# A change to a kernel

A Trainium2 kernel in raw Bass. Each change is traced through the code before it is run; then its result is given, and at the end why.

## The inputs

From the reference program:

~~~python
D_MODEL = 1024
BATCH = 1
SEQ = 128
DEPTH = 1
DEC_BATCH = 1
DEC_SEQ = 1024
PAST_LEN = 128
GRID_W = 64
H_A = 8
DK_A = 128
DV_A = 128
D_QK = H_A * DK_A
D_VA = H_A * DV_A
CHUNK = 64
CONV_K = 4
CONV_PAD_L = 2
D_B = 1024
NB_B = 8
BW_B = D_B // NB_B
LRU_C = 8.0
EPS = 1e-6
OFF_QKV = 2 * D_QK + D_VA
OFF_ZA = OFF_QKV + D_VA
OFF_XB = OFF_ZA + D_B
OFF_ZB = OFF_XB + D_B
IN_COLS = OFF_ZB + 4 * H_A
kernel_name = 'hybrid_gdn_rglru_prefix_diffusion_step'
~~~

The reference program's inputs, by name, type and shape:

~~~text
x_prompt: float32 [1, 128, 1024]
x_sample: float32 [1, 1024, 1024]
state_a_fwd: float32 [1, 1, 8, 128, 128]
state_a_bwd: float32 [1, 1, 8, 128, 128]
state_b_fwd: float32 [1, 1, 1024]
state_b_bwd: float32 [1, 1, 1024]
c: float32 [1, 1024]
c_ctx: float32 [1024]
norm_w: float32 [1, 1024]
w_mod: float32 [1, 1024, 3072]
b_mod: float32 [1, 3072]
w_in: float32 [1, 1024, 6176]
conv_a_w: float32 [1, 4, 3072]
conv_a_b: float32 [1, 3072]
a_log_fwd: float32 [1, 8]
dt_bias_fwd: float32 [1, 8]
a_log_bwd: float32 [1, 8]
dt_bias_bwd: float32 [1, 8]
onorm_a_w: float32 [1, 128]
conv_b_w: float32 [1, 4, 1024]
conv_b_b: float32 [1, 1024]
lru_wa_fwd: float32 [1, 8, 128, 128]
lru_ba_fwd: float32 [1, 1024]
lru_wx_fwd: float32 [1, 8, 128, 128]
lru_bx_fwd: float32 [1, 1024]
lru_lambda_fwd: float32 [1, 1024]
lru_wa_bwd: float32 [1, 8, 128, 128]
lru_ba_bwd: float32 [1, 1024]
lru_wx_bwd: float32 [1, 8, 128, 128]
lru_bx_bwd: float32 [1, 1024]
lru_lambda_bwd: float32 [1, 1024]
w_proj_a: float32 [1, 1024, 1024]
w_proj_b: float32 [1, 1024, 1024]
w_gate: float32 [1, 1024, 2048]
b_gate: float32 [1, 2048]
w_out: float32 [1, 1024, 1024]
final_norm_w: float32 [1024]
~~~

## The kernel

This version passes the check below. Parts that the changes do not touch are left out, as marked.

~~~python
from contextlib import ExitStack
import concourse.bass as bass
import numpy as np
from concourse import mybir
F32 = mybir.dt.float32
F32R = mybir.dt.float32r
ALU = mybir.AluOpType
ACT = mybir.ActivationFunctionType
AX = mybir.AxisListType
P = 128
D = 1024
KT = D // P
# ... lines 13 to 17 left out
NG = NT // TG
GW = TG * P
DIRS = 2
# ... lines 21 to 24 left out
TAPS, PAD_L = 4, 2
GAP = TAPS - 1
# ... lines 27 to 70 left out
def split_product(pe, out, hi, lo, rhi, rlo, k, last, stop=True):
    pe.matmul(out, hi, rhi, start=(k == 0), stop=False)
    pe.matmul(out, hi, rlo, start=False, stop=False)
    return pe.matmul(out, lo, rhi, start=False, stop=(last and stop))
# ... lines 75 to 84 left out
def front_stage(nc, R, A, oa, rows, decay_rows, gate_rows):
    with ExitStack() as ctx:
# ... lines 87 to 139 left out
        dtb, alog, ea = (sb(n, [P, DIRS, H]) for n in ("dt_bias", "a_log", "exp_a_log"))
        lu, lw, ll, lr = (sb(n, [P, DIRS * H]) for n in ("lam_u", "lam_w", "lam_l", "lam_r"))
        state = sb("d_state", [P, DIRS, P])
        state0 = sb("d_state0", [P, DIRS, P])
        vnu = sb("d_vnu", [P, DIRS, P])
        vk = sb("d_vk", [P, DIRS, P])
        vn = sb("d_vn", [P, DIRS, P])
        ssk = sb("d_ssk", [P, NT])
        ssk4 = sb("d_ssk4", [P, NT])
        rinv = sb("d_rinv", [P, NT])
        root = sb("d_root", [P, NT])
        ncol = sb("d_nc", [P, DIRS, NT])
        nrest = sb("d_nc_rest", [P, DIRS, NT])
        ssq = sb("d_ssq", [P, 2, NT])
        sso = sb("d_sso", [P, NT])
        osum = sb("d_osum", [P, NT])
        ro = sb("d_ro", [P, NT])
        half = sb("d_half", [P, 2, NT])
        bank = [ctx.enter_context(nc.psum_tensor(f"db{i}", [P, 512], F32)) for i in range(8)]
        kacc = kq[:, 0:NT, :]
        cc = kq[:, NT:NI, :].rearrange("p t c -> p (t c)")
        batch = qg[:, :, :, :].rearrange("p d t c -> p (d t c)")
        amat, xmat, tmp = batch[:, 0:BB], batch[:, BB:2 * BB], batch[:, 2 * BB:2 * BB + 2 * P]
        row = (rows[:, 0, :], rows[:, 1, :], row2[:, :])
        row_of = lambda h, c: row[2 if h == H - 1 and c == 3 else (h + (2, 0, 1, 2)[c]) % 3]
        spans = lambda g: ((PAD_L, 0, CTX), (PAD_L + LAT0, CTX, GW)) if g == 0 else ((PAD_L + GAP + g * GW, 0, GW),)
        NF = NG + 1
        vinv = lambda d, t: (w1, w2)[d][:, d * NT + t, :]
        einv = lambda d, t: (w2, w1)[d][:, d * NT + t, :]
        rc = (slice(0, 3 * B), slice(B, P))
        S = {n: sem("d_" + n) for n in (
            "w_in", "w_hi", "w_lo",  "proj_mm", "proj_out", "clear", "taps", "tap0", "silu_t", "silu", "sq_q", "ssq_mm", "ssq",
            "kt", "ssk", "kn", "ssk4", "nc", "root", "kk", "u", "bf", "bb", "bin", "uz", "x_set", "sol", "t1", "t2",
            "w1d", "w1p", "w2c", "w2p", "w_lod", "tz", "vt_mm", "vt", "kq_mm", "kqt", "mt", "mt_out", "it", "it_out", "eg_in",
            "qg", "gr_in", "dsel", "dexp", "st_in", "p1", "vnu", "p2", "vk", "vn", "p3", "st", "st0", "st_store", "ov",
            "consts_in", "rows_in", "small_in", "rows_zero", "c_in", "c_t", "c_done", "sil_c_t", "silu_c", "ident_in", "wm0", "wm1",
            "wm2", "wm3", "x0", "x1", "x2", "rows_t", "par_done", "mod_k", "mod_row", "mod_t", "mod", "x_sq", "x_ms", "x_rstd", "x_n", "x_t",
            "x_e", "wg_hi", "wg_lo", "h_f", "h_hi", "h_lo", "g_mm", "g_row", "g_t", "g_copy", "act_exp", "dve_w", "act_ln",
            "act_th", "gates_raw", "beta", "cum_mm", "cum_exp", "dec_t", "dec_copy", "dec_out", "gl_in0", "gl_in1", "gl_in2", "gl_mm",
            "gl_copy", "gl_bias", "gl_row", "gl_out", "o0", "osq", "osum", "ro", "kacc", "z_t", "z2", "ot", "fin", "oa_store", "own")}
        ctx.callback(nc.all_engine_barrier)
        ctx.callback(lambda: nc.clear_and_free_semaphores(sems))
        block = ctx.enter_context(nc.Block())
        w_in = A["w_in"][0].rearrange("(k p) n -> p k n", p=P)
        conv_a = A["conv_a_w"][0].rearrange("a (r p) -> (a r) p", p=P)
        row1 = lambda name: A[name][0].rearrange("(r p) -> r p", p=P)
        bcast = lambda name: A[name].broadcast_to([P, H])
        sources = [
            (0, 0, conv_a, 96), (0, 96, row1("conv_a_b"), 24), (0, 120, row1("norm_w"), KT),
            (1, 0, A["conv_b_w"][0].rearrange("a (r p) -> (a r) p", p=P), 32), (1, 32, row1("conv_b_b"), 8),
            (1, 40, row1("lru_ba_fwd"), 8), (1, 48, row1("lru_bx_fwd"), 8),
            (1, 56, row1("lru_ba_bwd"), 8), (1, 64, row1("lru_bx_bwd"), 8),
            (1, 72, row1("lru_lambda_fwd"), 8), (1, 80, row1("lru_lambda_bwd"), 8),
            (1, 88, row1("b_gate"), 16), (1, 104, row1("onorm_a_w"), 1),
            (2, 0, A["c_ctx"].rearrange("(r p) -> r p", p=P), 8), (2, 8, row1("c"), 8),
            (2, 16, A["state_b_fwd"][0, 0].rearrange("(r p) -> r p", p=P), 8),
            (2, 24, A["state_b_bwd"][0, 0].rearrange("(r p) -> r p", p=P), 8),
            (2, 32, row1("b_mod")[0:2 * KT, :], 2 * KT),
        ]
        small = [(dtb[:, 0, :], bcast("dt_bias_fwd")), (dtb[:, 1, :], bcast("dt_bias_bwd")),
                 (alog[:, 0, :], bcast("a_log_fwd")), (alog[:, 1, :], bcast("a_log_bwd")),
                 (wg, A["w_in"][0, :, 6 * D:6 * D + 4 * H].rearrange("(k p) n -> p k n", p=P))]
        consts = [(tri, A["consts"][:, 0:M_ID * P]), (ones_, A["consts"][:, M_ONE * P:NM * P])]
        NW, NX = 4, 3
        B_SHIFT, B_SCALE = PC + 32, PC + 40
        order = lambda h, s: 3 * h + ((0, 2, 1)[s] if h == 0 else s)
        QKV = (1, 2, 0)
        PRE, PERW = 3, 4
        NBLK = PRE + PERW * (H - 1) + 3
        STEPS = NT
        block_of = lambda h, c: PRE + PERW * h + (c if h < H - 1 or c < 2 else 2)
        column_of = [D, 0, 2 * D]
        for h_ in range(H):
            column_of += ([c * D + (h_ + 1) * P for c in QKV] if h_ < H - 1 else [4 * D, 5 * D]) + [3 * D + h_ * P]
        def low_done(eng, j):
            h, c = divmod(j - PRE, PERW)
            if j < PRE or c < 2 or j == 0:
                eng.wait_ge(S["w_lo"], j + 1 if j < PRE else PRE + 2 * h + c + 1)
            else:
                eng.wait_ge(S["w_lod"], 2 * h + c - 1)
        def step_tile(s, d):
            return s if (s == 0 or d == 0) else NT - s
# ... lines 222 to 228 stand in the diff
                if j:
                    low_done(sp, j - 1)
                sp.dma_start(wst[:, :, :], w_in[:, :, column_of[j]:column_of[j] + P]).then_inc(S["w_in"], 16)
            def decay_in(h):
                for d in range(DIRS):
                    src = decay_rows[GR_NEGCUM * DIRS + d, h * NT:(h + 1) * NT, :].rearrange("t p -> (t p)").unsqueeze(0)
                    sp.dma_start(dt[:, d * NT:(d + 1) * NT, :].rearrange("p t c -> p (t c)"),
                                 src.broadcast_to([P, NT * P])).then_inc(S["gr_in"], 16)
            def state_in(h):
                if h:
                    sp.wait_ge(S["ov"], h * STEPS * DIRS)
                for d, name in enumerate(("state_a_fwd", "state_a_bwd")):
                    sp.dma_start(state[:, d, :], A[name][0, 0, h]).then_inc(S["st_in"], 16)
            def store_branch(h):
                sp.wait_ge(S["fin"], (h + 1) * NF)
                sp.dma_start(oa[h * P:(h + 1) * P, :], cc).then_inc(S["oa_store"], 16)
            def x_load(t):
                src = A["x_prompt"][0] if t == 0 else A["x_sample"][0, (t - 1) * P:t * P, :]
                if t >= NX:
                    sp.wait_ge(S["x_n"], t - NX + 1)
                sp.dma_start(x[t % NX], src).then_inc(S[f"x{t % NX}"], 16)
            def mod_load(n):
                if n >= NW:
                    sp.wait_ge(S["mod_k"], n - NW + 1)
                sp.dma_start(wmod[n % NW], A["w_mod"][0, n // 2 * P:(n // 2 + 1) * P, n % 2 * D:(n % 2 + 1) * D]
                             ).then_inc(S[f"wm{n % NW}"], 16)
            for a, src in enumerate((A["c_ctx"], A["c"][0])):
                sp.dma_start(crow[a * KT:(a + 1) * KT, :], src.rearrange("(k p) -> k p", p=P)).then_inc(S["c_in"], 16)
            x_load(0)
            x_load(1)
            sp.wait_ge(S["rows_zero"], 1)
            for t in range(NT):
                if t < KT:
                    mod_load(2 * t)
                    mod_load(2 * t + 1)
                if t + 2 < NT:
                    x_load(t + 2)
                if t in (1, 2):
                    for c, r, src, n in sources[(t - 1) * 9:t * 9]:
                        sp.dma_start(rows_in_[r:r + n, c, :], src).then_inc(S["rows_in"], 16)
                elif t == 3:
                    for dst, src in small:
                        sp.dma_start(dst, src).then_inc(S["small_in"], 16)
                elif t == 4:
                    load(0)
                elif t == 5:
                    for dst, src in consts:
                        sp.dma_start(dst, src).then_inc(S["consts_in"], 16)
                elif t == 7:
                    load(1)
            load(2)
            load(3)
            sp.wait_ge(S["dec_copy"], 1)
            sp.dma_start(decay_rows.rearrange("a r p -> r a p"), dec_rows).then_inc(S["dec_out"], 16)
            sp.wait_ge(S["dec_out"], 16)
            decay_in(0)
            def gate_rows_in(ks):
                for k in ks:
                    if k == 0:
                        sp.wait_ge(S["taps"], 3 * H)
                    elif k == 1:
                        sp.wait_ge(S["vt_mm"], H * NG)
                    elif k == 2:
                        sp.wait_ge(S["z2"], H - 1)
                    else:
                        sp.wait_ge(S["gl_mm"], k - NL + 1)
                    sp.dma_start(wlast[k % NL], A["w_mod"][0, k * P:(k + 1) * P, 2 * D:3 * D]
                                 ).then_inc(S[f"gl_in{k % NL}"], 16)
            for h in range(H):
                last = h == H - 1
                state_in(h)
                load(block_of(h, 1))
                if not last:
                    load(block_of(h, 2))
                if last:
                    gate_rows_in((0, 1))
                    load(block_of(h, 3))
                    gate_rows_in((2,))
                    store_branch(h - 1)
                    gate_rows_in(range(3, KT))
# ... lines 309 to 315 left out
                if not last:
                    sp.wait_ge(S["kqt"], (h + 1) * NG * DIRS)
# ... lines 318 to 325 left out
                if not last:
# ... lines 327 to 338 left out
        def _(pool):
# ... lines 340 to 386 left out
            for h in range(H):
                last = h == H - 1
# ... lines 389 to 416 left out
                if not last:
# ... lines 418 to 424 left out
        def _(act):
# ... lines 426 to 467 left out
            def first_tap(h, s):
# ... lines 469 to 473 left out
                elif s == 1:
                    act.wait_ge(S["vt_mm"], h * NG)
                elif s == 2:
# ... lines 477 to 479 left out
            def silu_tanh(h, s):
                act.wait_ge(S["taps"], order(h, s) + 1)
                if order(h, s):
                    act.wait_ge(S["silu"], order(h, s))
# ... lines 484 to 487 left out
            def square_q(h):
                act.wait_ge(S["silu"], order(h, 2) + 1)
# ... lines 490 to 579 left out
            for h in range(H):
                last = h == H - 1
# ... lines 582 to 618 left out
                if not last:
# ... lines 620 to 623 left out
                if not last:
# ... lines 625 to 634 left out
                def rows_out(d):
                    for g in range(NG):
                        n = d * NG + g
                        act.wait_ge(S["mt"], h * 2 * NG + n + 1)
                        act.activation(umat[:, d * NT + TG * g:d * NT + TG * (g + 1), rc[d]],
                                       mt_bank(n)[:, 0:TG * 3 * B].rearrange("p (t c) -> p t c", c=3 * B), ACT.Copy
                                       ).then_inc(S["mt_out"], 1)
# ... lines 642 to 646 left out
                def back_out(level, d):
                    width = level * B
                    dst = (w1, w2)[d]
                    prow = (3 - level) * B if d == 0 else (level - 1) * B
                    irow = prow if d == 0 else level * B
                    col = (4 - level) * B if d == 0 else 0
                    parts = ((0, NT),) if level == 1 else ((0, 5), (5, NT))
                    for p, (t0, t1) in enumerate(parts):
                        act.wait_ge(S["it"], h * 10 + (0, 2, 6)[level - 1] + d * len(parts) + p + 1)
                        act.activation(dst[irow:irow + B, d * NT + t0:d * NT + t1, col:col + width],
                                       back_bank(level, d, p)[prow:prow + B, 0:(t1 - t0) * width].rearrange(
# ... lines 658 to 660 left out
                if not last:
# ... lines 662 to 667 left out
                if not last:
                    high(block_of(h + 1, 0))
                for s in range(STEPS):
# ... lines 671 to 688 left out
                    if not last:
# ... lines 690 to 693 left out
                        elif s == 1:
                            silu_tanh(h + 1, 1)
                        elif s == 5:
                            silu_tanh(h + 1, 2)
                        elif s == 7:
# ... lines 699 to 701 left out
                    elif s == STEPS - 1:
# ... lines 703 to 707 left out
        def _(pe):
# ... lines 709 to 797 left out
                    mm = pe.matmul(bank[2 + n][:, d * HT:(d + 1) * HT], pair[d],
                                   gam[:, d].rearrange("p h t -> p (h t)"), start=True, stop=True)
                mm.then_inc(S["cum_mm"], 1)
            project(2, 0)
            pe.wait_ge(S["cum_exp"], 2)
            for a, kind in enumerate((G_NEGCUM, G_EXPCUM)):
                for d in range(DIRS):
                    mm = pe.transpose(bank[1][0:HT, (2 * a + d) * P:(2 * a + d + 1) * P],
                                      R.gates[:, kind, d].rearrange("p h t -> p (h t)"), ident)
            mm.then_inc(S["dec_t"], 1)
            project(2, 1)
            project(2, 2)
            pe.wait_ge(S["cum_exp"], 4)
            for h in range(H):
                last = h == H - 1
                key = lambda t: k2[:, h % 2, tile_at(t):tile_at(t) + P]
                query = lambda t: q2[:, tile_at(t):tile_at(t) + P]
                value = lambda t: v2[:, tile_at(t):tile_at(t) + P]
                pe.wait_ge(S["sq_q"], h + 1)
                for t in range(NT):
                    mm = pe.matmul(bank[5][:, t:t + 1], cb_[:, tile_at(t):tile_at(t) + P], ones, start=True, stop=True)
                mm.then_inc(S["ssq_mm"], 1)
                for g in range(NG):
                    turned(bank[2 + g], key, g).then_inc(S["kt"], 1)
                def gram(g, at):
                    for t in range(TG * g, TG * (g + 1)):
                        mm = pe.matmul(at[:, t % TG * P:(t % TG + 1) * P], key(t), key(t), start=True, stop=True)
                    mm.then_inc(S["kk"], 1)
                pe.wait_ge(S["ssq"], h + 1)
                gram(0, bank[5])
                project(block_of(h, 0), 0)
                pe.wait_ge(S["kn"], h * NG + 1)
                gram(1, bank[2])
                pe.wait_ge(S["kn"], h * NG + 2)
                gram(2, bank[3])
                pe.wait_ge(S["kn"], h * NG + 3)
                if h == 0:
                    pe.wait_ge(S["silu"], 3)
                turned(bank[4], value, 0).then_inc(S["vt_mm"], 1)
                project(block_of(h, 0), 1)
                pe.wait_ge(S["u"], h * 2 * NG + 2)
                turned(bank[5], value, 1).then_inc(S["vt_mm"], 1)
                pe.wait_ge(S["u"], h * 2 * NG + 4)
                turned(bank[2], value, 2).then_inc(S["vt_mm"], 1)
                project(block_of(h, 0), 2)
                if h:
                    pe.wait_ge(S["u"], h * 2 * NG + 6)
                    for g, b in enumerate((3, 0, 1)):
                        branch_turned(h - 1, g, bank[b])
                for g, b in enumerate((4, 5, 2)):
                    pe.wait_ge(S["vt"], h * NG + g + 1)
                    for t in range(TG * g, TG * (g + 1)):
                        mm = pe.matmul(bank[b][:, t % TG * P:(t % TG + 1) * P], key(t), query(t), start=True, stop=True)
                    mm.then_inc(S["kq_mm"], 1)
                for g in range(NG):
                    project(block_of(h, 1), g)
                if not last:
                    for g in range(NG):
                        project(block_of(h, 2), g)
                else:
                    pe.wait_ge(S["proj_out"], block_of(h, 3) * NG)
                    for k in range(KT):
                        pe.wait_ge(S[f"gl_in{k % NL}"], 16 * (k // NL + 1))
                        for n in range(2):
                            mm = pe.matmul(bank[6 + n][0:2, :], sc[:, :, k], wlast[k % NL][:, n * 512:(n + 1) * 512],
                                           start=(k == 0), stop=(k == KT - 1))
                        mm.then_inc(S["gl_mm"], 1)
                if not last:
                    project(block_of(h, 3), 0, range(0, 4))
                pe.wait_ge(S["uz"], (h + 1) * Q)
                if h:
                    pe.wait_ge(S["fin"], h * NF)
                for n in range(2 * NG):
                    d, g = divmod(n, NG)
                    if n == 0:
                        pe.wait_ge(S["w2c"], h * 4 + 2)
                        pe.wait_ge(S["w2p"], h * 4 + 2)
                    elif n == NG:
                        if last:
                            pe.wait_ge(S["gl_row"], 2)
# ... lines 878 to 884 stand in the diff
                    mm.then_inc(S["mt"], 1)
                def back(level, d):
                    width = level * B
                    col = (4 - level) * B if d == 0 else 0
                    parts = ((0, NT),) if level == 1 else ((0, 5), (5, NT))
                    for p, (t0, t1) in enumerate(parts):
                        for t in range(t0, t1):
                            mm = pe.matmul(back_bank(level, d, p)[0:3 * B, (t - t0) * width:(t - t0 + 1) * width],
                                           umat[:, d * NT + t, rc[d]], vinv(d, t)[:, col:col + width],
                                           start=True, stop=True)
                        mm.then_inc(S["it"], 1)
                project(block_of(h, 3), 0, range(6, KT))
                pe.wait_ge(S["mt_out"], h * 2 * NG + NG)
                back(1, 0)
                pe.wait_ge(S["mt_out"], h * 2 * NG + 2 * NG)
                pe.wait_ge(S["w2c"], h * 4 + 4)
# ... lines 901 to 906 stand in the diff
                back(2, 1)
                project(block_of(h, 3), 1, range(2, 3))
                pe.wait_ge(S["it_out"], h * 10 + 4)
                back(3, 0)
# ... lines 911 to 917 stand in the diff
                        project(block_of(h, 3), g, (k,))
                def outputs(s):
                    for d in range(DIRS):
                        t = step_tile(s, d)
                        pe.wait_ge(S["vn"], (h * STEPS + s) * DIRS + d + 1)
                        at = bank[0][:, 0:P] if t == 0 else bank[(t - 1) // 4][:, (t - 1) % 4 * P:((t - 1) % 4 + 1) * P]
                        pe.matmul(at, kq[:, d * NT + t, :], vn[:, d, :], start=(s == 0 and d == 0),
                                  stop=(s == 0 and d == 1) or s == STEPS - 1,
                                  skip_group_check=True).then_inc(S["ov"], 1)
                pe.wait_ge(S["it_out"], h * 10 + 10)
                for s in range(STEPS):
                    if s:
                        if s == 1:
                            pe.wait_ge(S["st_in"], (h + 1) * 16 * DIRS)
                            pe.wait_ge(S["st0"], (h + 1) * DIRS)
                        for d in range(DIRS):
                            t = step_tile(s, d)
                            if s > 1:
                                pe.wait_ge(S["st"], (h * (STEPS - 2) + s - 2) * DIRS + d + 1)
                            pe.matmul(bank[2 + 2 * d][:, 0:P], key(t), state[:, d, :], start=True, stop=True
                                      ).then_inc(S["p1"], 1)
                    if s:
                        fill(s)
                    for d in range(DIRS):
                        t = step_tile(s, d)
                        if s:
                            pe.wait_ge(S["vnu"], (h * (STEPS - 1) + s - 1) * DIRS + d + 1)
                            pe.wait_ge(S["vn"], (h * STEPS + s - 1) * DIRS + d + 1)
                        elif d == 0:
                            pe.wait_ge(S["vt"], (h + 1) * NG)
                        pe.matmul(bank[3 + 2 * d][:, 0:P], vinv(d, t), vnu[:, d, :] if s else vt[:, t, :],
                                  start=True, stop=True).then_inc(S["p2"], 1)
                    if s == 0:
                        fill(s)
                    else:
                        if s == 1:
                            pe.wait_ge(S["qg"], (h + 1) * DIRS)
                            pe.wait_ge(S["o0"], h + 1)
                        for d in range(DIRS):
                            t = step_tile(s, d)
                            pe.matmul(bank[(t - 1) // 4][:, (t - 1) % 4 * P:((t - 1) % 4 + 1) * P], qg[:, d, t, :],
                                      state[:, d, :], start=(s == 1), stop=False, skip_group_check=True)
                    if s < STEPS - 1:
                        for d in range(DIRS):
                            t = step_tile(s, d)
                            pe.wait_ge(S["vk"], (h * (STEPS - 1) + s) * DIRS + d + 1)
                            pe.matmul(bank[2 + 2 * d][:, P:2 * P], kn[:, t, :], vk[:, d, :], start=True, stop=True
                                      ).then_inc(S["p3"], 1)
                    outputs(s)
            for g, b in enumerate((3, 0, 1)):
                branch_turned(H - 1, g, bank[b])
        @block.vector
        def _(dve):
            n_own = [0]
            def link(ins):
                n_own[0] += 1
                ins.then_inc(S["own"], 1)
                dve.wait_ge(S["own"], n_own[0])
            def conv(h, s, taps):
                dst, c, src = (k2[:, h % 2, :], v2[:, :], q2[:, :])[s], QKV[s], row_of(h - 1, s)
                par = lambda a: R.par[:, PA_CONV + (a * 3 + c) * H + h:PA_CONV + (a * 3 + c) * H + h + 1]
                j = order(0, s) if h == 0 else block_of(h - 1, s)
                for a in taps:
                    if a == 1 and h:
                        dve.wait_ge(S["tap0"], 3 * (h - 1) + s + 1)
                    if a == 0:
                        dve.wait_ge(S["proj_out"], (j + 1) * NG)
                        ins = dve.tensor_scalar(dst, src[:, 0:CONV], par(0), par(4), ALU.mult, ALU.add)
                    else:
                        ins = dve.scalar_tensor_tensor(out=dst, in0=src[:, a:a + CONV], scalar=par(a),
                                                       in1=dst, op0=ALU.mult, op1=ALU.add)
                    if a < TAPS - 1:
                        link(ins)
                    else:
                        ins.then_inc(S["taps"], 1)
            def silu(h, s):
                dst = (k2[:, h % 2, :], v2[:, :], q2[:, :])[s]
                dve.wait_ge(S["silu_t"], order(h, s) + 1)
                dve.scalar_tensor_tensor(out=dst, in0=cb_[:, :], scalar=1.0, in1=dst, op0=ALU.add,
                                         op1=ALU.mult).then_inc(S["silu"], 1)
# ... lines 998 to 1105 left out
            conv(0, 0, range(TAPS))
            dve.wait_ge(S["dec_t"], 1)
            dve.tensor_copy(dec_rows.rearrange("r a p -> r (a p)"), bank[1][0:HT, :]).then_inc(S["dec_copy"], 1)
            silu(0, 0)
            conv(0, 2, range(TAPS))
# ... lines 1111 to 1114 left out
            silu(0, 2)
            conv(0, 1, range(TAPS))
            for h in range(H):
                last = h == H - 1
# ... lines 1119 to 1130 left out
                                             ).then_inc(S["nc"], 1)
                dve.wait_ge(S["nc"], (h + 1) * DIRS)
                if h == 0:
                    silu(0, 1)
                for g in range(NG):
                    dve.wait_ge(S["kk"], h * NG + g + 1)
                    for d in range(DIRS):
                        if g == 0:
                            dve.wait_ge(S["dexp"], h * NI + (d + 1) * NT)
                        for t in range(TG * g, TG * (g + 1)):
                            ins = dve.scalar_tensor_tensor(out=umat[:, d * NT + t, :],
                                                           in0=bank[(5, 2, 3)[g]][:, t % TG * P:(t % TG + 1) * P],
                                                           scalar=ncol[:, d, t:t + 1], in1=dt[:, d * NT + t, :],
                                                           op0=ALU.mult, op1=ALU.mult)
                        ins.then_inc(S["u"], 1)
                    if h and g == 1:
                        norms(h - 1)
                for d in range(DIRS):
                    ins = dve.tensor_tensor(nrest[:, d, :], ncol[:, d, :], R.gates[:, G_EXPREST, d, h, :], ALU.mult)
                link(ins)
                dve.wait_ge(S["u"], (h + 1) * 2 * NG)
                if h:
                    dve.wait_ge(S["w1p"], h * 2)
                    dve.wait_ge(S["w1d"], h * 2)
                for b in range(Q):
                    bs = slice(b * B, (b + 1) * B)
                    dve.transpose(out=temp[bs, :].rearrange("p (b n) -> p n b", n=B)[:, 0:NT, :],
                                  in_=umat[bs, 0:NT, bs]).then_inc(S["bf"], 1)
                dve.wait_ge(S["bf"], (h + 1) * Q)
                dve.wait_ge(S["bb"], (h + 1) * Q)
                dve.wait_ge(S["tz"], h + 1)
                if h:
                    dve.wait_ge(S["ov"], h * STEPS * DIRS)
                dve.transpose(out=amat, in_=temp[:, :]).then_inc(S["bin"], 1)
                dve.wait_ge(S["bin"], h + 1)
                dve.wait_ge(S["x_set"], 2 * h + 2)
                def solve(k):
                    n, m = B - 1 - k, k + 1
                    prod = tmp[:, 0:n * m].rearrange("p (i c) -> p i c", c=m)
                    low_rows = xmat[:, (k + 1) * B:BB].rearrange("p (i c) -> p i c", c=B)[:, :, 0:m]
                    link(dve.tensor_tensor(prod, amat[:, k * B + k + 1:(k + 1) * B].unsqueeze(2).broadcast_to([P, n, m]),
                                           xmat[:, k * B:k * B + m].unsqueeze(1).broadcast_to([P, n, m]), ALU.mult))
                    link(dve.tensor_tensor(low_rows, low_rows, prod, ALU.add))
                for k in range(B - 1):
                    solve(k)
                    if h and k == 10:
                        z_gate(h - 1)
                    elif not last and k == 12:
                        low(block_of(h, 2))
                    elif h and k in (13, 14, 15):
                        branch_out(h - 1, k - 13)
                    elif k == 26:
                        low(block_of(h, 3))
                dve.transpose(out=amat.rearrange("p (c n) -> p c n", n=B),
                              in_=xmat.rearrange("p (i c) -> p c i", c=B)).then_inc(S["t2"], 1)
                dve.transpose(out=temp[:, :], in_=xmat).then_inc(S["t1"], 1)
                dve.wait_ge(S["t1"], h + 1)
                if last:
                    dve.wait_ge(S["gl_mm"], KT)
                    dve.wait_ge(S["gl_bias"], 16)
                    for n in range(2):
                        ns = slice(n * 512, (n + 1) * 512)
                        dve.tensor_tensor(wlast[0][0:2, ns], bank[6 + n][0:2, :], wlast[1][0:2, ns], ALU.add
                                          ).then_inc(S["gl_row"], 1)
                for b in range(2):
                    bs = slice(b * B, (b + 1) * B)
                    dve.tensor_copy(w1[bs, :, bs], temp[bs, :].rearrange("p (b n) -> p n b", n=B)[:, 0:NI, :]
                                    ).then_inc(S["w1d"], 1)
                if h:
                    dve.wait_ge(S["oa_store"], h * 16)
                for g in range(NG):
                    dve.wait_ge(S["kq_mm"], h * NG + g + 1)
                    for d in range(DIRS):
                        ts = slice(d * NT + TG * g, d * NT + TG * (g + 1))
                        dve.tensor_tensor(kq[:, ts, :], v3(bank[(4, 5, 2)[g]][:, 0:GW]), dt[:, ts, :], ALU.mult
                                          ).then_inc(S["kqt"], 1)
                def scaled_queries(d):
                    dve.wait_ge(S["eg_in"], (h + 1) * DIRS * 16)
                    dve.tensor_tensor(qg[:, d, 1:NT, :].rearrange("p t c -> p (t c)"),
                                      qg[:, d, 1:NT, :].rearrange("p t c -> p (t c)"), q2[:, LAT0:LAT0 + LAT],
# ... lines 1211 to 1220 stand in the diff
                            t = step_tile(s, d)
                            dve.wait_ge(S["p1"], (h * (STEPS - 1) + s - 1) * DIRS + d + 1)
                            dve.scalar_tensor_tensor(out=vnu[:, d, :], in0=bank[2 + 2 * d][:, 0:P],
                                                     scalar=R.column(G_EXPCUM, h, d, t), in1=vt[:, t, :], op0=ALU.mult,
                                                     op1=ALU.add).then_inc(S["vnu"], 1)
                    if s < STEPS - 1:
                        for d in range(DIRS):
                            t = step_tile(s, d)
                            dve.wait_ge(S["p2"], (h * STEPS + s) * DIRS + d + 1)
                            if s:
                                dve.wait_ge(S["p3"], (h * (STEPS - 1) + s - 1) * DIRS + d + 1)
                            dve.tensor_scalar(vk[:, d, :], bank[3 + 2 * d][:, 0:P], nrest[:, d, t:t + 1], None, ALU.mult
                                              ).then_inc(S["vk"], 1)
                        if s:
                            for d in range(DIRS):
                                t = step_tile(s, d)
                                dve.wait_ge(S["p3"], (h * (STEPS - 1) + s) * DIRS + d + 1)
                                dve.scalar_tensor_tensor(out=state[:, d, :], in0=state[:, d, :],
                                                         scalar=R.column(G_EXPALL, h, d, t),
# ... lines 1240 to 1251 stand in the diff
            z_gate(H - 1)
            for g in range(NG):
                branch_out(H - 1, g)
def tail_stage(nc, R, A, oa, ob, gb, gate_rows, rows):
    with ExitStack() as ctx:
        sb = lambda name, shape, dt=F32: ctx.enter_context(nc.sbuf_tensor(name, shape, dt))
        sems = []
        def sem(name):
            sems.append(nc.alloc_semaphore(name))
            return sems[-1]
        mixed = sb("mixed", [P, KT, TOK])
        wst = sb("s_w", [P, 2, KT, P])
        whi = sb("s_w_hi", [P, 2, KT, P], F32R)
        wlo = sb("s_w_lo", [P, 2, KT, P], F32R)
        with nc.sbuf_tensor("l_tg", [P, 4, CONV], F32) as tg:
            pass
        m_in = sb("m_in", [P, 2, TOK])
        hi5, lo5 = sb("o_w_hi5", [P, D], F32R), sb("o_w_lo5", [P, D], F32R)
        sb("l_pad", [P, 4 * CONV - 2 * TOK - 2 * D])
        with ExitStack() as early:
            eb = lambda name, shape: early.enter_context(nc.sbuf_tensor(name, shape, F32))
            a = eb("l_a", [P, DIRS, CONV])
            th = eb("l_th", [P, DIRS, CONV])
            z2 = eb("l_z2", [P, TOK])
            zt = eb("l_zt", [P, TOK])
            xc = eb("l_xc", [P, CONV])
            gst = eb("l_gates", [P, 2, TOK])
            gw = eb("l_gate_w", [P, 4, P])
        NMORE = KT - 3
        whi_more = sb("o_w_hi", [P, NMORE, D], F32R)
        wlo_more = sb("o_w_lo", [P, NMORE, D], F32R)
        sb("o_pad", [P, 2 * DIRS * CONV + 2 * TOK + CONV + 2 * TOK + 4 * P - 2 * NMORE * D])
        nb = R.gates[:, :, :, :, :].rearrange("p a d h t -> p (a d h t)")[0:DIRS * H, 0:P]
        ss = sb("o_ss", [P, 2])
        ms = sb("o_ms", [P, 2])
        rs = sb("o_rs", [P, 2])
        mhalf = sb("o_mhalf", [P, 1])
        bank = [ctx.enter_context(nc.psum_tensor(f"mb{i}", [P, 512], F32)) for i in range(8)]
        raw, zraw = rows[:, 0, :], rows[:, 1, 0:TOK]
        NO = 3
        ost = (rows[:, 0, 0:TOK], rows[:, 1, 0:TOK], m_in[:, 1, :])
        sg = m_in[:, 0, :]
        x = wst[:, :, :, :].rearrange("p a k n -> p a (k n)")
        y, sq, fw = mixed[:, 0:2, 0:D], mixed[:, 2, 0:D], mixed[:, 3, 0:D]
        gate = rows[:, :, 0:D]
        HALF = D // 2
        GN = CONV // NG
        NGATE = 4 * NG
        S = {n: sem("t_" + n) for n in (
            "w_in0", "w_in1", "w_hi", "w_lo", "mm", "gw_in", "gate_mm", "gate_t", "taps", "own", "z_t", "z2", "a", "th", "a2",
            "m", "root", "p", "b", "scan", "states", "out", "store", "nb_t", "nb", "nb_out", "xz_out", "gate", "gb_out0", "gb_out1", "gb_in",
             "o_in0", "o_in1", "o_in2", "o_hi", "o_lo", "tile", "fold", "mix", "mix_hi", "mix_lo",
            "gate_in", "half", "x_in0", "x_in1", "o_mm", "scaled", "y", "ss", "ms", "rs", "fin", "store0", "store1", "g_half")}
        ctx.callback(nc.all_engine_barrier)
        ctx.callback(lambda: nc.clear_and_free_semaphores(sems))
        block = ctx.enter_context(nc.Block())
        w_in = A["w_in"][0].rearrange("(k p) n -> p k n", p=P)
        w_gate = A["w_gate"][0].rearrange("(k p) n -> p k n", p=P)
        w_br = [A[n][0].rearrange("(k p) n -> p k n", p=P) for n in ("w_proj_a", "w_proj_b")]
        gate_w = [A[n][0] for n in ("lru_wa_fwd", "lru_wx_fwd", "lru_wa_bwd", "lru_wx_bwd")]
        blocks, turn_of, n_gate = [], [], 0
        for i in range(H):
            kinds = "xgzg" if i < H - 2 else "xgz" if i == H - 2 else "ggg"
            turn_of.append(len(blocks))
            for kind in kinds:
                if kind == "g":
                    blocks.append(("g", n_gate))
                    n_gate += 1
                else:
                    blocks.append((kind, i + 1))
        turn_of.append(len(blocks))
        FIRST_A = len(blocks)
        FIRST_B = FIRST_A + KT
        blocks += [("a", k) for k in range(KT)] + [("b", k) for k in range(KT)]
        NB = len(blocks)
        stream = list(range(FIRST_B))
        for k in range(KT):
            stream += [FIRST_B + k] + ([NB + k] if k < KT - 2 else [])
        stream += [NB + KT - 2, NB + KT - 1]
        place = {item: j for j, item in enumerate(stream)}
# ... lines 1332 to 1363 left out
        def _(sp):
# ... lines 1365 to 1373 left out
            def branch_in(n):
# ... lines 1375 to 1377 left out
                elif n == 1:
                    sp.wait_ge(S["z2"], H)
                elif n == 2:
# ... lines 1381 to 1397 left out
            for p in range(FIRST_A):
# ... lines 1399 to 1405 left out
                elif p == turn_of[i]:
                    for n in range(2):
                        branch_in(n)
                elif p == FIRST_A - 2:
                    branch_in(2)
                elif p == FIRST_A - 1:
# ... lines 1412 to 1478 left out
        def _(act):
            def high(item):
# ... lines 1481 to 1484 left out
                elif item == NB:
# ... lines 1486 to 1488 left out
                elif item >= NB + KT - 2:
                    act.wait_ge(S["mm"], (item - KT + 1) * NG)
                act.activation(whi_of(item), wst[:, j % 2], ACT.Copy).then_inc(S["w_hi"], 1)
            def evac(p, g):
# ... lines 1493 to 1498 left out
                elif kind == "z":
# ... lines 1500 to 1502 left out
                elif kind == "g":
# ... lines 1504 to 1589 left out
        def _(pe):
# ... lines 1591 to 1597 left out
            def project(p):
# ... lines 1599 to 1601 left out
                for g, ks in groups:
# ... lines 1603 to 1611 left out
                    elif p in (FIRST_A - 1, FIRST_B - 1, NB - 1) and g == NG - 1:
# ... lines 1613 to 1653 left out
        def _(dve):
# ... lines 1655 to 1659 left out
            def convolve(i):
# ... lines 1661 to 1663 left out
                for k in range(1, TAPS):
                    ins = dve.scalar_tensor_tensor(out=xc[:, :], in0=raw[:, k:k + CONV], scalar=par(k, i),
                                                   in1=xc[:, :], op0=ALU.mult, op1=ALU.add)
                    if k < TAPS - 1:
# ... lines 1668 to 1810 left out
~~~

## The check

Each version is built for the chip and then run in the instruction-level simulator with its race detector on. The run must end, and the outputs must be finite and agree with the reference within bounds. A version can fail by a data race, a semaphore race, a deadlock, NaN or inf, wrong values, a read of memory that it has not written, or a refusal by the build. The simulator fills memory that was never written with NaN and refuses most reads of bytes that still belong to an earlier tile.

## Change 1, to the kernel above

~~~diff
--- before.py
+++ after.py
@@ -222,7 +222,7 @@
         def back_bank(level, d, p):
             return bank[d if level == 1 else (2 + 2 * d + p if level == 2 else 2 * d + p)]
         def mt_bank(n):
-            return bank[(0, 1, 3, 2, 4, 5)[n]]
+            return bank[(0, 1, 3)[n % NG]]
         @block.sync
         def _(sp):
             def load(j):
@@ -878,7 +878,8 @@
                         project(block_of(h, 3), 0, range(0 if last else 4, 6))
                         pe.wait_ge(S["w1p"], (h + 1) * 2)
                         pe.wait_ge(S["w1d"], (h + 1) * 2)
-                        pe.wait_ge(S["kqt"], (h + 1) * NG * DIRS)
+                    if n >= NG:
+                        pe.wait_ge(S["mt_out"], h * 2 * NG + n - NG + 1)
                     for t in range(TG * g, TG * (g + 1)):
                         mm = pe.matmul(mt_bank(n)[:, t % TG * 3 * B:(t % TG + 1) * 3 * B], umat[:, d * NT + t, :],
                                        einv(d, t)[:, rc[d]], start=True, stop=True)
@@ -901,6 +902,7 @@
                 pe.wait_ge(S["w2p"], h * 4 + 4)
                 back(1, 1)
                 project(block_of(h, 3), 1, range(0, 2))
+                pe.wait_ge(S["kqt"], (h + 1) * NG * DIRS)
                 pe.wait_ge(S["it_out"], h * 10 + 1)
                 back(2, 0)
                 pe.wait_ge(S["it_out"], h * 10 + 2)
@@ -911,7 +913,7 @@
                 pe.wait_ge(S["it_out"], h * 10 + 6)
                 back(3, 1)
                 units = [(g, k) for g in range(1, NG) for k in range(KT)][3:]
-                per_step = (1, 2, 0, 2, 2, 2, 2, 2, 0) if not last else (1, 2, 1, 2, 1, 2, 1, 2, 1)
+                per_step = (1, 2, 2, 2, 2, 1, 2, 1, 0) if not last else (1, 2, 1, 2, 1, 2, 1, 2, 1)
                 def fill(s):
                     first = sum(per_step[:s])
                     for g, k in units[first:first + per_step[s]]:
@@ -1211,10 +1213,10 @@
                                       ALU.mult).then_inc(S["qg"], 1)
                 if not last:
                     conv(h + 1, 0, range(1, TAPS))
+                    conv(h + 1, 1, range(1, TAPS))
+                    silu(h + 1, 0)
                 for d in range(DIRS):
                     scaled_queries(d)
-                if not last:
-                    conv(h + 1, 1, range(1, TAPS))
                 for s in range(STEPS):
                     if s:
                         for d in range(DIRS):
@@ -1240,12 +1242,10 @@
                                                          in1=bank[2 + 2 * d][:, P:2 * P], op0=ALU.mult, op1=ALU.add
                                                          ).then_inc(S["st"], 1)
                     if not last:
-                        if s == 0:
-                            silu(h + 1, 0)
-                        elif s == 2:
+                        if s == 2:
                             silu(h + 1, 1)
-                        elif s in (3, 4, 5):
-                            conv(h + 1, 2, (s - 2,))
+                        elif s in (1, 3, 4):
+                            conv(h + 1, 2, ((1, 3, 4).index(s) + 1,))
                         elif s == 6:
                             silu(h + 1, 2)
             norms(H - 1)
~~~

### Trace

1. Hunks in order.
 - `mt_bank`: banks for n = 0..5 go from 0,1,3,2,4,5 to 0,1,3,0,1,3. It is used by PE (the writer) and by ACT's `rows_out` (the reader).
 - PE `mt` loop: the `kqt` wait at n == NG goes. For n >= NG a wait on `mt_out` >= 6h + n − 2 comes in.
 - PE: the `kqt` wait returns just before the wait for `it_out` 10h + 1 and `back(2, 0)`.
 - `per_step` for heads other than the last is re-dealt.
 - DVE: `conv(h + 1, 1, ...)` and `silu(h + 1, 0)` move ahead of `scaled_queries`. This touches v2, k2, cb_, `tap0`, `taps`, `silu_t` and `silu`.
 - DVE step loop: taps 1, 2, 3 of `conv(h + 1, 2)` move from steps 3, 4, 5 to 1, 3, 4 (q2).

2. Sizes. SEQ 128 plus DEC_SEQ 1024 gives nine tiles, so NT = 9. The (5, 2, 3) and (4, 5, 2) bank lists indexed by g give NG = 3, and TG = 3. B = 32 agrees with `rc = (slice(0, 3 * B), slice(B, P))` on 128 columns. One `mt` bank therefore receives 3 × 96 = 288 fp32 columns, 1152 bytes, inside a 2 KiB bank.

3. Reuse inside the `mt` loop, h = 0. n = 0, 1, 2 write banks 0, 1, 3 and bring `mt` to 3. n = 3 waits for `mt_out` >= 1 and then writes bank 0. ACT's `rows_out(0)` reads `mt_bank(0)` and increments `mt_out` on that same activation, so the first read of bank 0 is finished. n = 4 waits for 2 (bank 1) and n = 5 waits for 3 (bank 3). For h = 7 the values are 43, 44, 45, each the count of the matching `rows_out(0)` read. The overwrites within the loop are closed by the added wait.

4. Dropped `kqt` wait. It guarded banks 4, 5, 2, where `kq_mm` wrote and DVE reads `v3(bank[(4, 5, 2)[g]][:, 0:GW])`. The `mt` loop no longer touches those banks. `back(1, d)` uses bank[d], that is 0 and 1. `back(2, 0)` uses 2 and 3, and `back(2, 1)` uses 4 and 5. Both follow the re-inserted `pe.wait_ge(S["kqt"], (h + 1) * NG * DIRS)`, and `back(3, ...)` on 0 to 3 comes later still. The kq products are safe.

5. Is the second use of bank 0 protected until ACT has read it? After the loop PE's order is:
 - `project(block_of(h, 3), 0, range(6, KT))`
 - `pe.wait_ge(S["mt_out"], h * 2 * NG + NG)`
 - `back(1, 0)`
 - `pe.wait_ge(S["mt_out"], h * 2 * NG + 2 * NG)`
 - `back(1, 1)`

 For h = 0 the wait ahead of `back(1, 0)` asks for `mt_out` >= 3. That value was already required by n = 5, so the wait adds nothing. The read of n = 3 is the fourth `mt_out` increment: `rows_out(1)`, g = 0 waits for `mt` >= 4 and reads `mt_bank(3)[:, 0:288]`, which is now bank 0.

6. What `back(1, 0)` writes: `back_bank(1, 0, 0)` = bank[0], partitions 0:96, columns 0 to 9 × 32 = 288. These are the columns that n = 3 filled (partitions 0:96 of them), with `start=True`. Before the change n = 3 lay in bank 2, and bank 0 held only n = 0, so a wait for 3 sufficed. Now it covers n = 0, 1, 2 only.

7. Could something else order ACT's fourth read before PE's `back(1, 0)`? Between them PE has only the two trailing k slices of projection group 0. The body of `project` is left out. It is the same group begun earlier with `range(0, 4)` and continued with `range(..., 6)`, and no printed wait there names an increment that ACT issues after its fourth read. The w2c/w2p waits after `back(1, 0)` come too late. If ACT lags, PE overwrites n = 3's product before it reaches `umat`. If ACT is mid-read, a TensorE write and a ScalarE read meet in one bank and quadrant, which the Trainium skill's PSUM page gives as a collision that the hardware does not arbitrate. Engines have separate instruction streams, so PE's order by itself does not hold ACT back.

8. The other second uses. n = 4 in bank 1 is next overwritten by `back(1, 1)`, behind `mt_out` >= 6h + 6. n = 5 in bank 3 is next overwritten by `back(2, 0)` part 1, later still. Only bank 0 is open, and it is open in every head.

9. `per_step`: 1+2+2+2+2+1+2+1+0 = 13, and `units` has 16 − 3 = 13 entries. The last head's tuple is untouched. No unit is lost.

10. DVE moves. `conv(h + 1, 1)` still waits for `tap0` >= 3h + 2. The first tap into v2 waits on ACT for `vt_mm`, so PE's reads of the old v2 are over. `conv(h + 1, 2)`, tap 1, waits for `tap0` >= 3h + 3. Its q2 write comes after DVE's `scaled_queries` in program order. ACT's first-tap wait for s == 2 is left out.

11. `silu(h + 1, 0)` now blocks DVE until `silu_t` reaches 3(h + 1) + 1, before DVE produces `vk` for step 0. PE needs `vk` for `p3` of step 0 and then issues `outputs(0)`. Whether ACT issues `silu_tanh(h + 1, 0)` before any wait that depends on `p3` or `ov` lies in the left-out part around lines 662 to 693. A cycle is possible but cannot be shown, and even so it would come after `back(1, 0)` of the same head.

12. Weighing. The bank 0 fault is met first, in head 0, between PE's `back(1, 0)` write and ACT's `rows_out(1)` g = 0 read. The printed waits leave it unordered on every schedule, so a race detector should report it whichever side arrives first. A deadlock from the early `silu` is a weaker and later possibility. The forecast is a data race on PSUM bank 0.

Verdict before the run: it fails with a data race (chance of passing: 6 in 100).

### Result

The version failed with a data race.

~~~text
PsumBankConflict: PSUM bank conflict (core 0): Activation READ(db0) and the earlier PE WRITE(db0) both use PSUM bank 0, partitions 0-31, and nothing orders them: the earlier instruction is PE instruction #735 and engine Activation is only synchronized with PE instructions through #722.
Prior Instruction I-3804 :  PE Matmult wait:S[d_mt_out]>=3 out=[dt.float32@db0_set:[[512, 96], [1, 32]]] in=[dt.float32@d_w1_set+96:[[2304, 128], [1, 32]], dt.float32@d_u_set:[[2304, 128], [1, 96]]] start_tensor_calc=True stop_tensor_calc=True tile_size=(128, 128) tile_position=(0, 0) 
Current Instruction I-1018 : ACT Activation wait:S[d_mt]>=4 out=[dt.float32@d_u_set+1184:[[2304, 128], [128, 3], [1, 96]]] in=[dt.float32@db0_set:[[512, 128], [1, 288]], 0, 1, 0] func=ActivationFunctionType.Copy  update:S[d_mt_out]++1
~~~

## Trying a fix

Steps 5 to 7 found this fault: PE #735 is `back(1, 0)` on `db0`, waiting only for `d_mt_out` >= 3; the unordered Activation read, waiting for `d_mt` >= 4, is `rows_out(1)`, g = 0. The repair must demand that fourth read, in every head.

~~~diff
--- before.py
+++ after.py
@@ -896,5 +896,5 @@
                         mm.then_inc(S["it"], 1)
                 project(block_of(h, 3), 0, range(6, KT))
-                pe.wait_ge(S["mt_out"], h * 2 * NG + NG)
+                pe.wait_ge(S["mt_out"], h * 2 * NG + NG + 1)
                 back(1, 0)
                 pe.wait_ge(S["mt_out"], h * 2 * NG + 2 * NG)
~~~

The fourth `mt_out` increment comes from the read of bank 0, so `back(1, 0)` follows it. A deadlock there is unlikely: ACT reached that read knowing PE only through #722, so it cannot have waited for the `it` of `back(1, 0)` first. The remaining risk is the moved DVE work: `silu(h + 1, 0)` and the tap at step 1 wait on ACT lines left out, where a cycle could hide. A pass is more likely than not. Chance of passing: 72 in 100.

The patched version passed the check.

The pass confirms that one more `mt_out` count before `back(1, 0)` closes the pair in the simulator, without a deadlock; the patched version was not run on a chip. It cures the fault with exactly the missing read and keeps every line of the change. It gives up the overlap of `back(1, 0)` with that fourth read. The early `silu` and the moved taps passed with it, but no run tested them alone.

## Why change 1 failed

The PSUM page of the Trainium skill gives the rule that decides: a TensorE write and a ScalarE read of one bank and quadrant need a semaphore between them. In the earlier kernel n = 3 used bank 2, so a wait for 3 covered every `mt` read of bank 0. On a chip the two could collide, or `back(1, 0)` could overwrite n = 3's product before ACT copied it.

The trace in hindsight. Steps 5 and 6 decided it, and both hold. Step 7 left the body of `project` unseen; the message confirms that nothing orders the pair. Step 10's wait for s == 2 and step 11's suspected cycle rested on left-out lines. The patched version keeps the early `silu(h + 1, 0)` and the moved taps, and its run showed neither a deadlock nor a race on q2.

To carry over. When PSUM outputs are folded onto fewer banks, find the next writer of each reused bank and recount its wait: a count that covered the bank's first reader may not cover its second.
